# A change to a kernel

A Trainium2 kernel in raw Bass. Each change is traced through the code before it is run; then its result is given, and at the end why.

## The inputs

From the reference program:

~~~python
D_MODEL = 1024
BATCH = 1
SEQ = 512
DEPTH = 2
CHUNK = 64
MEM_LEN = 256
EPS = 1e-6
NEG_INF = -1e30
A_Q_HEADS = 8
A_KV_HEADS = 2
A_HEAD_DIM = 64
A_WINDOW = 128
A_WIN_CHUNKS = A_WINDOW // CHUNK
A_WIDTH = A_Q_HEADS * A_HEAD_DIM
B_HEADS = 4
B_KEY_DIM = 128
B_VAL_DIM = 128
B_WIDTH = B_HEADS * B_VAL_DIM
ROT_BASE = 10000.0
C_WIDTH = D_MODEL
C_CONV = 3
X_HEADS = 4
X_HEAD_DIM = D_MODEL // X_HEADS
EVEN_SPLITS = (A_WIDTH,
               A_KV_HEADS * A_HEAD_DIM,
               A_KV_HEADS * A_HEAD_DIM,
               A_WIDTH,
               B_HEADS * B_KEY_DIM,
               B_HEADS * B_KEY_DIM,
               B_WIDTH,
               B_WIDTH)
EVEN_IN = sum(EVEN_SPLITS)
EVEN_SPLIT_POINTS = tuple(int(p) for p in np.cumsum(EVEN_SPLITS)[:-1])
MIX_WIDTH = A_WIDTH + B_WIDTH
ODD_IN = 4 * C_WIDTH
N_EVEN = (DEPTH + 1) // 2
N_ODD = DEPTH // 2
DEPTH_2 = 1
POOL_WINDOWS = (2, 4, 8, 16)
POOL_GROUPS = 4
POOL_GROUP_DIM = D_MODEL // 8
MLA_HEADS = 8
def setup_inputs(seed=0):
    out = dict(first_inputs(seed))
    for name, value in second_inputs(seed + 1).items():
        if name != "x":
            out[name + "_2"] = value
    return out
def setup_inputs(seed=0):
    import zlib
    import numpy as np
    out = dict(_drawn_inputs(seed))
    spreads = {}
    factors = {'e_norm': 3.01,
     'e_sink': 64.0,
     'o_norm': 2.917,
     'o_conv_b': 3.846,
     'c_norm': 8.0,
     'c_mem_norm': 8.0,
     'gate_b_2': 6.28,
     'q_norm_g_2': 5.214,
     'kv_norm_g_2': 5.827,
     'mem_norm_g_2': 8.0,
     'b_router_group_2': 64.0,
     'b_router_expert_2': 31.384,
     'pool_scale_2': 8.0,
     'ffn_norm_g_2': 4.813}
    for name, (base, spread) in spreads.items():
        noise = np.random.default_rng([zlib.crc32(name.encode()), seed]).standard_normal(out[name].shape)
        drawn = base * np.exp(spread * noise) if base else spread * noise
        out[name] = __import__('jax').numpy.asarray(drawn.astype(out[name].dtype))
    for name, factor in factors.items():
        out[name] = (out[name] * factor).astype(out[name].dtype)
    return out
~~~

## The kernel

This version passes the check below. Parts that the changes do not touch are left out, as marked.

~~~python
from contextlib import ExitStack
import numpy as np
import concourse.bass as bass
from concourse import mybir
F32 = mybir.dt.float32
F32R = mybir.dt.float32r
I32 = mybir.dt.int32
ALU = mybir.AluOpType
ACT = mybir.ActivationFunctionType
AX = mybir.AxisListType
P = 128
T = 512
TT = T // P
D = 1024
KT = D // P
# ... lines 16 to 20 left out
RING = 3
BANKS = 4
EXPERTS, GROUPS, FFN = 32, 4, 256
EPG = EXPERTS // GROUPS
SLOTS = 64
PAIRS = EXPERTS // 2
QUADS = EXPERTS // 4
ROUNDS = T // SLOTS
VECTORS = {}
# ... lines 30 to 37 left out
STREAM = [
# ... lines 39 to 51 left out
    ("g_pool", 12, 16, "each"), ("xq", 4, 4, "each"), ("g_mem", 12, 16, "each"),
    ("w_out", 8, 8, "each"),
]
UNIT0, ACC0, RELEASE = {}, {}, []
_u = _a = _used = 0
for _name, _n, _accs, _ends in STREAM:
    UNIT0[_name], ACC0[_name] = _u, _a
    for _i in range(_n):
        if _name in ("g_pool", "g_mem"):
# ... lines 61 to 63 left out
        if _ends == "each" or _i == _n - 1:
            RELEASE.append(("full", _done))
# ... lines 66 to 70 left out
UNITS = _u
UNITS_PADDED = -(-UNITS // RING) * RING
def build(nc, stream, x_in, mem_in, mem2_in, vectors, tables, decay, window, causal, pool_edge, positions, ident_in,
          router_w, router_b, iota_in, slot_in, before_in, w_gu, w_dn, out):
    ctx = ExitStack()
    with ctx:
        def sb(name, shape, dt=F32):
# ... lines 78 to 91 stand in the diff
        arena = sb("arena", [P, 11264])
        sumsq = sb("sumsq", [P, T])
        RB = sb("RB", [P, T])
        RBm = sb("RBm", [P, MEM])
        sq = sb("sq", [P, 2, T])
        ident = sb("ident", [P, P])
        ones = sb("ones", [P, P])
        vec = sb("vec", [P, N_VECTORS])
        root = sb("root", [P, 4])
        rc = sb("rc", [P, 4])
        rcm = sb("rcm", [P, 4])
        rck = sb("rck", [P, 4])
        eps = sb("eps", [P, 1])
        mx = sb("mx", [P, 4, 2])
        nb = sb("nb", [P, 4, 2])
        den = sb("den", [P, 4, 2])
# ... lines 108 to 113 stand in the diff
        S = ps("S", [P, 2, T])
        TR = ps("TR", [P, T])
        O = ps("O", [P, T])
        def V(name, j):
            return vec[:, VECTORS[name][0] + j:VECTORS[name][0] + j + 1]
        def A(lo, *shape):
            n = int(np.prod(shape))
            v = arena[:, lo:lo + n]
            if len(shape) == 2:
                v = v.rearrange("p (a b) -> p a b", a=shape[0])
            return v
# ... lines 125 to 128 left out
        landed = [sem(f"unit_landed{i}") for i in range(RING)]
        high = sem("unit_high")
        low = sem("unit_low")
        used = sem("unit_used")
        full = sem("acc_full")
        evac = sem("acc_evacuated")
# ... lines 135 to 144 left out
        y_ready = sem("y_ready")
# ... lines 146 to 180 left out
        rt_e = sem("router_exp")
        tm_full = sem("by_token_full")
        tm_hi = sem("by_token_high")
        tm_lo = sem("by_token_low")
        rk_land = sem("rank_tables_landed")
        m_ready = sem("assigned_ready")
        rk_full = sem("rank_full")
        flag = sem("overflow_known")
        ex_gu = [sem(f"expert_gu{i}") for i in range(2)]
        ex_dn = [sem(f"expert_down{i}") for i in range(2)]
        sel_done = sem("select_ready")
        wsel_done = sem("weighted_ready")
        ws_ready = sem("slot_weight_ready")
        slots_up = sem("slots_moved")
        ga_full = sem("gathered")
        xg_a = sem("gathered_copied_a")
        xg_d = sem("gathered_copied_d")
        st_full = sem("select_t_full")
        st_ready = sem("select_t_ready")
# ... lines 200 to 209 stand in the diff
        sc_full = sem("scattered")
        x_add = sem("moe_added")
        moe_end = sem("moe_end")
        fin = sem("final_tiles")
        stored = sem("out_stored")
# ... lines 215 to 219 left out
        for i, (name, n, w, split) in enumerate(NORMS):
# ... lines 221 to 223 left out
        YB = {}
        n = 0
        for name, k in (("swa", 4), ("ret", 4), ("conv", 8), ("pooled", 4), ("merged", 8)):
            YB[name] = n
# ... lines 228 to 230 left out
        for name, k in (("swa", 4), ("ret", 4), ("conv", 8), ("pooled", 4), ("y_pool", 4), ("merged", 8)):
            YL[name] = n
            n += k
        SU = {}
# ... lines 235 to 253 left out
        bq, bk = U[:, 0:4, :], U[:, 4:8, :]
        Umem = U[:, 0:4, :].rearrange("p a (b c) -> p (a b) c", c=MEM)
        xk, xv = A(0, KT, MEM), A(2048, 2, D)
# ... lines 257 to 267 left out
        qn, kn = U[:, 0:4, :], U[:, 4:8, :]
# ... lines 269 to 273 left out
        k2t, v2t = A(5120, 4, MEM), A(6144, 2, T)
        P2, PT2 = A(0, 2, T), A(1024, 4, T)
        rw = A(0, KT, 36)
        r_b, r_iota = A(288, 36), A(324, 32)
        r_lg = A(356, 4, 36)
# ... lines 279 to 288 stand in the diff
        wslot = A(10752, 2)
        count_max, overflow = A(10756, 1), A(10757, 1).bitcast(I32)
        counts = A(10760, EXPERTS)
        tok_hi = xa_hi[:, :, :].rearrange("p (t a) c -> p t (a c)", t=TT)
        tok_lo = xa_lo[:, :, :].rearrange("p (t a) c -> p t (a c)", t=TT)
        sel = yb_hi[:, 0:4, :].rearrange("p a b -> p (a b)")[:, 0:TT * 2 * P].rearrange("p (t s) -> p t s", t=TT)
        wsel = U[:, 6:8, :].rearrange("p a b -> p (a b)").rearrange("p (t s) -> p t s", t=TT)
        sel_t = [yb_hi[:, 4 + i, :] for i in range(2)]
# ... lines 297 to 305 stand in the diff
            return u % 4
        def score(u, lo, hi):
            first = ACC0["e_ag"] + u // TT if u < SU["x0"] else 0
            return S[:, at(u), lo:hi] if at(u) < 2 else G[:, (first + at(u)) % BANKS, lo:hi]
        def prob(probs, u, lo, hi):
            return probs[:, at(u), lo:hi] if at(u) < 2 else sq[:, at(u) - 2, lo:hi]
        def ret_o(h):
            return O[:, :] if h % 2 == 0 else TR[:, :]
        def ret_sums(h):
            return G[:, (ACC0["e_bg"] + h + 2) % BANKS, :]
        def x_o(j):
            return O[:, :] if j < 4 or j % 2 == 0 else TR[:, :]
        block = ctx.enter_context(nc.Block())
        @block.sync
        def _(sp):
            sp.dma_start(vec[:, :], vectors).then_inc(vec_land, 16)
            sp.dma_start(w_ring[:, 0, :], stream[0]).then_inc(landed[0], 16)
            for f in range(KT):
                sp.dma_start(X[:, f, :], x_in[:, f, :]).then_inc(x_land[f], 16)
            sp.dma_start(ident[:, :], ident_in).then_inc(boot, 16)
            sp.dma_start(cosT, tables[0]).then_inc(boot, 16)
            sp.dma_start(sinT, tables[1]).then_inc(boot, 16)
            sp.dma_start(RBm[:, :], window).then_inc(boot, 16)
            for n in range(1, RING):
                sp.dma_start(w_ring[:, n, :], stream[n]).then_inc(landed[n], 16)
            with sp.Fori(1, UNITS_PADDED // RING) as r:
                for s in range(RING):
                    sp.wait_ge(low, r * RING + (s + 1 - RING))
# ... lines 334 to 361 stand in the diff
            sp.wait_ge(stored, 16 * KT)
        @block.gpsimd
        def _(pool):
            nc.gpsimd.memset(ones[:, :], 1.0).then_inc(consts, 1)
            nc.gpsimd.memset(eps[:, :], EPS).then_inc(consts, 1)
            def lows(first, last):
                with pool.Fori(first // RING, last // RING) as r:
                    for s in range(RING):
                        pool.wait_ge(high, r * RING + (s + 1))
# ... lines 371 to 390 stand in the diff
            state = {"high": 0}
            def highs_through(n):
                while state["high"] <= min(n, UNITS_PADDED - 1):
                    m = state["high"]
                    act.wait_ge(landed[m % RING], 16 * (m // RING + 1))
                    if m >= RING:
                        kind, value = RELEASE[m - RING]
                        act.wait_ge(full if kind == "full" else used, value)
                    nc.scalar.activation(hi_ring[:, m % RING, :], w_ring[:, m % RING, :], ACT.Copy).then_inc(high, 1)
                    state["high"] += 1
            def unit_done(name, i):
                highs_through(UNIT0[name] + i + RING)
            def norm_tile(name, f, src, gain, dst, ready):
# ... lines 404 to 410 left out
                if split:
                    nc.scalar.activation(dst, src, ACT.Identity, scale=gain).then_inc(xhi, 1)
            def norm_root(name, width):
                i, _, _, n, w, _ = NB[name]
                act.wait_ge(col_full, i + 1)
                nc.scalar.activation(root[:, 0:w // P], O[:, 0:w // P], ACT.Sqrt, bias=eps[:, :],
                                     scale=1.0 / width).then_inc(col_root, 1)
            def exps(u, heads, width, scale, probs, sink=False):
# ... lines 419 to 421 left out
                for h in range(heads):
                    i = nc.scalar.activation(prob(probs, u, h * width, (h + 1) * width),
                                             score(u, h * width, (h + 1) * width), ACT.Exp,
                                             bias=nb[:, at(u), h:h + 1], scale=scale,
                                             accum_out=den[:, at(u), h:h + 1])
                if sink:
                    i = nc.scalar.activation(esnk[:, at(u), 0:heads], snk[:, at(u), 0:heads], ACT.Exp)
                i.then_inc(s_exp, 1)
            def copy_t(u, dst, width, shape=None):
                act.wait_ge(t_full, u + 1)
                src = TR[:, 0:width]
                if shape:
                    src = src.rearrange("p (a b) -> p a b", b=P)
                nc.scalar.activation(dst, src, ACT.Copy).then_inc(pt_ready, 1)
            def high_of(ready, src, dst):
                act.wait_ge(*ready)
                nc.scalar.activation(dst, src, ACT.Copy).then_inc(y_high, 1)
            def gate(acc, g, logits, result, func, bias=0.0):
                act.wait_ge(evac, acc + 1)
                nc.scalar.activation(result[:, g % 2, :], logits[:, g % 2, :], func, bias=bias).then_inc(gate_done, 1)
# ... lines 442 to 471 left out
            def ret_finish(h):
                act.wait_ge(rsum, h + 1)
                nc.scalar.activation(ret_root, ret_sums(h), ACT.Sqrt, bias=eps[:, :], scale=1.0 / P).then_inc(rroot, 1)
# ... lines 475 to 584 left out
            for g in range(4):
                high_of((y_ready, YB["pooled"] + g + 1), p_y32[:, g % 2, :], yb_hi[:, g, :])
# ... lines 587 to 590 left out
            for g in range(4):
                high_of((evac, ACC0["pool_w"] + g + 1), p_y32[:, g % 2, :], yb_hi[:, 4 + g, :])
# ... lines 593 to 606 left out
            for u in range(8):
# ... lines 608 to 611 left out
                if t == TT - 1:
                    for e in range(2):
                        j = 2 * hp + e
                        high_of((o_full, OB["x2"] + j + 1), O[:, :], yb_hi[:, j, :])
            branch("g_mem", GB["mem"], "gate_b2")
# ... lines 617 to 619 left out
            act.wait_ge(full, ACC0["g_mem"] + 16)
            for f in range(KT):
                high_of((y_ready, YB["merged"] + f + 1), U[:, f, :], xa_hi[:, f, :])
            act.dma_start(slot_id, slot_in).then_inc(rk_land, 16)
            act.dma_start(before, before_in).then_inc(rk_land, 16)
            residual("w_out", "ffn", None)
            act.wait_ge(rt_sum, 1)
            nc.scalar.activation(r_by_expert[0:36, :], S[0:36, 1, :], ACT.Copy).then_inc(rt_copy, 1)
            norm_root("ffn", D)
            act.wait_ge(rt_d, 1)
            nc.scalar.activation(r_t[0][:, :, 0:4], r_t[0][:, :, 0:4], ACT.Exp).then_inc(rt_e, 1)
            act.wait_ge(rt_d, 2)
            nc.scalar.activation(r_s[9], r_s[8], ACT.Exp).then_inc(rt_e, 1)
            for i in range(2 * TT):
# ... lines 634 to 674 stand in the diff
                quad(first + (QUADS - 1), more=False)
            round_of(0)
            act.wait_ge(flag, 1)
            with act.If(act.value_load(overflow[0:1, 0:1]) > 0):
                with act.Fori(1, ROUNDS) as rd:
                    round_of(rd)
            for f in range(KT):
                norm_tile("f2", f, X[:, f, :], None, None, (moe_end, 1))
            norm_root("f2", D)
        @block.vector
        def _(dve):
# ... lines 686 to 688 left out
            def note(ins):
                ins.then_inc(dve_order, 1)
                state["n"] += 1
            def settle():
                dve.wait_ge(dve_order, state["n"])
            def do(ins):
                note(ins)
                settle()
            def norm_tile(name, f, src, gain, hi, lo):
                i, base, sbase, n, w, split = NB[name]
                if split:
                    dve.wait_ge(xhi, sbase + f + 1)
                    nc.vector.scalar_tensor_tensor(lo, src, gain, hi, ALU.mult, ALU.subtract).then_inc(xlo, 1)
# ... lines 702 to 710 left out
            def norm_cols(name, dst):
# ... lines 712 to 714 left out
                for t in range(w // P):
                    ins = nc.vector.tensor_scalar(sq[:, 0, t * P:(t + 1) * P], ident[:, :], dst[:, t:t + 1], None,
                                                  ALU.mult)
                    if t < w // P - 1:
                        note(ins)
# ... lines 720 to 728 left out
            def take(a):
                dve.wait_ge(full, a + 1)
            def scaled(a, dst, by, w=T):
                take(a)
                nc.vector.tensor_tensor(dst, G[:, a % BANKS, 0:w], by, ALU.mult).then_inc(evac, 1)
            def by_token(a, dst, col):
                take(a)
                nc.vector.tensor_scalar(dst, G[:, a % BANKS, 0:T], col, None, ALU.mult).then_inc(evac, 1)
            def rotate_pair(a, heads, cos, sin):
# ... lines 738 to 741 left out
                nc.vector.tensor_tensor(rot4[:, 3, :], pB, cos, ALU.mult).then_inc(evac, 1)
                settle()
                dve.wait_ge(evac, a + 1)
# ... lines 745 to 750 left out
                ins.then_inc(evac, 1)
                settle()
                dve.wait_ge(evac, a + 2)
# ... lines 754 to 758 left out
            def maxima(u, heads, width, scale, mask=None, mask_at=0, sink=None):
                dve.wait_ge(s_full, u + 1)
                s = score(u, 0, heads * width).rearrange("p (h w) -> p h w", h=heads)
                if mask is not None:
                    for h in range(heads):
                        part = score(u, h * width + mask_at, (h + 1) * width)
# ... lines 765 to 770 left out
                else:
# ... lines 772 to 774 left out
                    nc.vector.tensor_tensor(snk[:, at(u), 0:heads], sink, mx[:, at(u), 0:heads],
                                            ALU.subtract).then_inc(s_max, 1)
                    settle()
            def normalise(u, heads, width, probs, sink=False):
# ... lines 779 to 783 left out
                for h in range(heads):
                    part = prob(probs, u, h * width, (h + 1) * width)
# ... lines 786 to 790 left out
            def low_of(src, hi, lo, signal):
                yl["high"] += 1
                dve.wait_ge(y_high, yl["high"])
                nc.vector.tensor_tensor(lo, src, hi, ALU.subtract).then_inc(signal, 1)
# ... lines 795 to 807 left out
            nc.vector.tensor_tensor(ak[64:P, 1, :], G[64:P, a % BANKS, :], RB[64:P, :], ALU.mult).then_inc(evac, 1)
# ... lines 809 to 821 left out
            ins.then_inc(evac, 1)
# ... lines 823 to 833 left out
            for u in range(16):
# ... lines 835 to 843 left out
                if t == TT - 1:
                    dve.wait_ge(gate_done, g + 1)
                    dve.wait_ge(o_full, j + 1)
                    nc.vector.tensor_tensor(e_y32[:, j % 2, :], O[:, :], e_gs[:, g % 2, :],
                                            ALU.mult).then_inc(y_ready, 1)
            swa_low(3)
            dve.wait_ge(decay_land, 16)
            def ret_y(h):
# ... lines 852 to 856 left out
                nc.vector.tensor_tensor(e_y32[:, h % 2, :], e_y32[:, h % 2, :], e_gs[:, g % 2, :],
                                        ALU.mult).then_inc(y_ready, 1)
# ... lines 859 to 880 left out
            def residual(stage, norm, gain, beside=None, also=None):
                tiles = 0
                for f in range(KT):
# ... lines 884 to 887 left out
                    nc.vector.tensor_tensor(X[:, f, :], X[:, f, :], G[:, a % BANKS, :], ALU.add).then_inc(evac, 1)
# ... lines 889 to 926 left out
            for f in range(KT):
# ... lines 928 to 931 left out
                dve.wait_ge(evac, a + 3)
# ... lines 933 to 940 left out
                nc.vector.tensor_tensor(c_y32[:, f % 2, :], c_cv, c_gs[:, g % 2, :], ALU.mult).then_inc(y_ready, 1)
# ... lines 942 to 990 left out
            nc.vector.tensor_copy(krope[0:64, 0, :], b_tmp[0:64, :]).then_inc(evac, 1)
            nc.vector.tensor_copy(krope[64:P, 1, :], b_tmp[64:P, :]).then_inc(evac, 1)
            dve.wait_ge(evac, a + 2)
# ... lines 994 to 996 left out
            for half in range(2):
# ... lines 998 to 1005 left out
                for e in range(2):
                    a = ACC0[f"uq{half}"] + 4 + 2 * e
                    take(a + 1)
                    nc.vector.tensor_tensor(sq[:, 0, :], G[:, a % BANKS, :], cosq, ALU.mult).then_inc(evac, 1)
                    do(nc.vector.tensor_tensor(sq[:, 1, :], G[:, (a + 1) % BANKS, :], sinq, ALU.mult))
                    dve.wait_ge(evac, a + 1)
                    nc.vector.tensor_tensor(qrope[:, e, :], sq[:, 0, :], sq[:, 1, :], ALU.add).then_inc(evac, 1)
                    dve.wait_ge(evac, a + 2)
# ... lines 1014 to 1027 left out
            for f in range(KT):
# ... lines 1029 to 1033 left out
                nc.vector.tensor_tensor(U[:, f, :], G[:, (a + 1) % BANKS, :], b_gs[:, g % 2, :],
                                        ALU.mult).then_inc(evac, 1)
# ... lines 1036 to 1042 left out
            for g in range(4):
                a = ACC0["pool"] + g
                scaled(a, pu[:, 16:16 + T], RB[:, :])
                dve.wait_ge(evac, a + 1)
# ... lines 1047 to 1056 left out
                nc.vector.tensor_tensor(y[:, 0:16], y[:, 0:16], pu[:, 16:32], ALU.subtract).then_inc(y_ready, 1)
# ... lines 1058 to 1062 left out
            for g in range(4):
                a = ACC0["pool_w"] + g
                take(a)
                nc.vector.tensor_scalar(p_y32[:, g % 2, :], G[:, a % BANKS, :], V("pool_scale", g), None,
                                        ALU.mult).then_inc(evac, 1)
                low_of(p_y32[:, g % 2, :], yb_hi[:, 4 + g, :], yb_lo[:, 4 + g, :], y_low)
            def branch(stage, g0, last=False):
                for f in range(0, KT, 2):
# ... lines 1071 to 1073 left out
                    for e in range(2):
                        dve.wait_ge(gate_done, g0 + f + e + 1)
                        take(a + 2 + e)
                        nc.vector.tensor_tensor(b_tmp, G[:, (a + 2 + e) % BANKS, :], b_gs[:, (g0 + f + e) % 2, :],
                                                ALU.mult).then_inc(evac, 1)
                        dve.wait_ge(evac, a + 3 + e)
                        ins = nc.vector.tensor_tensor(U[:, f + e, :], U[:, f + e, :], b_tmp, ALU.add)
                        if last:
                            ins.then_inc(y_ready, 1)
                            dve.wait_ge(y_ready, YB["merged"] + f + e + 1)
# ... lines 1084 to 1104 left out
            dve.wait_ge(y_low, YL["merged"] + KT)
            def router_input(f):
                dve.wait_ge(evac, ACC0["w_out"] + f + 1)
                nc.vector.tensor_scalar(U[:, f, :], X[:, f, :], V("ffn", f), None, ALU.mult).then_inc(rt_in, 1)
# ... lines 1109 to 1129 left out
            nc.vector.tensor_tensor(r_t[0][:, :, 0:GROUPS], lg, spread(r_s[0], GROUPS), ALU.subtract).then_inc(rt_d, 1)
# ... lines 1131 to 1134 left out
            for t in range(TT):
                note(nc.vector.tensor_tensor(r_t[3][:, t, :].rearrange("p (g e) -> p g e", g=GROUPS),
# ... lines 1137 to 1142 left out
            nc.vector.tensor_tensor(r_s[8], r_s[6], r_s[4], ALU.subtract).then_inc(rt_d, 1)
            nc.vector.tensor_tensor(r_t[6], r_t[4], r_t[5], ALU.add).then_inc(m_ready, 1)
            for f in range(KT):
                nc.vector.tensor_tensor(U[:, f, :], U[:, f, :], RB[:, :], ALU.mult).then_inc(h2_ready, 1)
# ... lines 1147 to 1151 left out
            note(nc.vector.memset(earlier[:, 0, :], 0.0))
# ... lines 1153 to 1155 left out
            note(nc.vector.tensor_tensor(r_t[2][:, 0, :], earlier[:, 3, :], of_tile[:, 3, :], ALU.add))
            do(nc.vector.tensor_tensor(rank, in_tile, earlier, ALU.add))
            do(nc.vector.scalar_tensor_tensor(rank, rank, 1.0, r_t[6], ALU.add, ALU.mult))
            note(nc.vector.tensor_scalar(rank, rank, -1.0, None, ALU.add))
            do(nc.vector.tensor_reduce(count_max, r_t[2][:, 0, :], AX.X, ALU.max))
            do(nc.vector.tensor_scalar(overflow, count_max, SLOTS + 0.5, None, ALU.is_gt))
# ... lines 1162 to 1167 left out
            do(nc.vector.tensor_tensor(r_t[5], r_t[5], spread(r_s[13], EXPERTS), ALU.mult))
            nc.vector.tensor_tensor(wc, r_t[4], r_t[5], ALU.add).then_inc(flag, 1)
            dve.wait_ge(flag, 1)
            dve.wait_ge(rk_land, 32)
            for i in range(2 * TT):
                dve.wait_ge(tm_hi, i + 1)
# ... lines 1174 to 1181 stand in the diff
                ids = slot_id[:, 0:SLOTS].unsqueeze(1).unsqueeze(1).broadcast_to([P, TT, 4, SLOTS])
                places = rank[:, :, bass.ds(r * 4, 4)].unsqueeze(3).broadcast_to([P, TT, 4, SLOTS])
                nc.vector.tensor_tensor(sel.rearrange("p t (e s) -> p t e s", e=4), places, ids,
                                        ALU.is_equal).then_inc(sel_done, 1)
                dve.wait_ge(sel_done, it + 1)
                weights = wc[:, :, bass.ds(r * 4, 4)].unsqueeze(3).broadcast_to([P, TT, 4, SLOTS])
                nc.vector.tensor_tensor(wsel.rearrange("p t (e s) -> p t e s", e=4),
                                        sel.bitcast(F32).rearrange("p t (e s) -> p t e s", e=4), weights,
                                        ALU.mult).then_inc(wsel_done, 1)
            def gathered(it):
                for b in range(2, 4):
                    dve.wait_ge(ga_full, it * 4 + (b + 1))
                    nc.vector.tensor_copy(xg[:, 2 * b:2 * b + 2, :], G[:, b, :].rearrange("p (a b) -> p a b", b=2 * P)
                                          ).then_inc(xg_d, 1)
            def add(it, first, last):
                for f in range(first, last):
                    dve.wait_ge(sc_full, it * KT + (f + 1))
                    dve.wait_ge(x_add, it * KT + (f + 1))
                    nc.vector.tensor_tensor(X[:, f, :], X[:, f, :], S[:, f % 2, :], ALU.add).then_inc(x_add, 1)
# ... lines 1201 to 1214 stand in the diff
                        nc.vector.scalar_tensor_tensor(ys_lo[:, c, :], G[:, c, :], wslot[:, p:p + 1],
                                                       ys_hi[:, c, :], ALU.mult, ALU.subtract).then_inc(ys_l, 1)
                hidden(0)
                if before:
                    add(it - 1, 4, KT)
                for p in range(2):
                    dve.wait_ge(st_full, it * 2 + (p + 1))
                    nc.vector.tensor_scalar(sel_t[p], G[:, 2 + p, :], 0.0, None, ALU.is_gt).then_inc(st_ready, 1)
# ... lines 1223 to 1231 stand in the diff
                    gathered(it + 1)
                add(it, 2, 4)
            def round_of(rd):
                first = rd * QUADS
                select(first, 0)
                gathered(first)
                quad(first, 0, before=False)
                with dve.Fori(1, QUADS - 1) as r:
                    quad(r + first, r)
                quad(first + (QUADS - 1), QUADS - 1, more=False)
                add(first + (QUADS - 1), 4, KT)
            round_of(0)
            with dve.If(dve.value_load(overflow[0:1, 0:1]) > 0):
                with dve.Fori(1, ROUNDS) as rd:
                    dve.wait_ge(sel_done, rd * QUADS)
                    nc.vector.tensor_scalar(slot_id, slot_id, float(SLOTS), None, ALU.add).then_inc(slots_up, 1)
                    dve.wait_ge(slots_up, rd)
                    round_of(rd)
# ... lines 1250 to 1253 left out
            for f in range(KT):
                nc.vector.scalar_tensor_tensor(U[:, f, :], X[:, f, :], V("final2", f), RB[:, :], ALU.mult,
                                               ALU.mult).then_inc(fin, 1)
        @block.tensor
        def _(pe):
            pe.wait_ge(consts, 2)
            def mm(*args, **kw):
                return nc.tensor.matmul(*args, **kw)
            def three(out_ap, n, cols, hi, lo, first, last, weights_move=False):
                wh, wl = hi_ring[:, n % RING, cols], lo_ring[:, n % RING, cols]
                for i, (w, x) in enumerate(((wh, hi), (wh, lo), (wl, hi))):
                    a, b = (x, w) if weights_move else (w, x)
                    ins = mm(out_ap, a, b, start=first and i == 0, stop=last and i == 2)
                return ins
            def bank_free(a):
                if a >= BANKS:
                    pe.wait_ge(evac, a - BANKS + 1)
            def unit_ready(n):
                pe.wait_ge(low, n + 1)
            def tile(name, i, hi, lo, w=T, acc=None, k0=0, k=KT, part=0, ready=None):
# ... lines 1274 to 1283 left out
                ins.then_inc(full, 1)
            def wide(name, units, tiles, hi, lo, k0=0, k=KT):
# ... lines 1286 to 1289 left out
                for i in range(units):
                    n = UNIT0[name] + i
                    unit_ready(n)
                    for t in range(tiles):
# ... lines 1294 to 1298 left out
                        if i == units - 1:
                            ins.then_inc(full, 1)
# ... lines 1301 to 1308 left out
            def norm_bc(name):
                i, _, _, _, w, _ = NB[name]
                pe.wait_ge(diag, i + 1)
                mm(TR[:, 0:w], ones[:, :], sq[:, 0, 0:w], start=True, stop=True).then_inc(bc_full, 1)
# ... lines 1313 to 1326 left out
            def scores_free(u):
                if u >= 4:
                    pe.wait_ge(s_exp, u - 2 if u < SU["x0"] and at(u) == 2 else u - 3)
# ... lines 1330 to 1349 left out
            ins.then_inc(full, 1)
# ... lines 1351 to 1360 left out
            def swa_values(u):
                j, t = divmod(u, TT)
                pe.wait_ge(pt_ready, u + 1)
                if t == 0 and j:
                    pe.wait_ge(y_ready, j)
# ... lines 1366 to 1373 left out
            pe.wait_ge(evac, ACC0["e_bv"] + 4)
# ... lines 1375 to 1391 left out
            def ret_sum(h):
                bank_free(ACC0["e_bg"] + h + 2)
                pe.wait_ge(rsq, h + 1)
                mm(ret_sums(h), ones[:, :], sq[:, 0, :], start=True, stop=True).then_inc(rsum, 1)
# ... lines 1396 to 1398 left out
            for h in range(4):
# ... lines 1400 to 1404 left out
                pe.wait_ge(y_ready, (4, 4, 5, 6)[h])
# ... lines 1406 to 1425 left out
            def cross(i, norm_name):
# ... lines 1427 to 1436 left out
                pe.wait_ge(evac, ACC0[f"q{i}"] + KT)
# ... lines 1438 to 1493 left out
            for half in range(2):
# ... lines 1495 to 1497 left out
                for j in range(8):
# ... lines 1499 to 1510 left out
                    ins.then_inc(full, 1)
                pe.wait_ge(evac, ACC0[f"uq{half}"] + 8)
                def scores(u):
# ... lines 1514 to 1519 left out
                    mm(s, qrope[:, hh // 2, q], krope[:, hh % 2, 0:w], start=False, stop=True).then_inc(s_full, 1)
# ... lines 1521 to 1561 left out
            pe.wait_ge(evac, ACC0["xq"] + 4)
# ... lines 1563 to 1597 left out
                tile("w_out", f, xa_hi, xa_lo, ready=(lambda kk: (y_low, YL["merged"] + kk + 1)) if f == 0 else None)
# ... lines 1599 to 1604 left out
            for t in range(TT):
                ins = nc.tensor.transpose(S[:, 0, t * 36:(t + 1) * 36], r_by_expert[0:36, t * P:(t + 1) * P],
                                          ident[0:36, 0:36])
# ... lines 1608 to 1612 left out
            mm(S[:, 1, 0:P], before, assigned, start=True, stop=True)
            mm(S[:, 1, P:2 * P], ones[:, :], assigned, start=True, stop=True).then_inc(rk_full, 1)
            for i in range(2 * TT):
# ... lines 1616 to 1618 left out
                for q in range(4):
                    pe.wait_ge(h2_ready, 4 * c + q + 1)
                    ins = nc.tensor.transpose(G[:, i % BANKS, q * P:(q + 1) * P], U[:, 4 * c + q, t * P:(t + 1) * P],
                                              ident[:, :])
                ins.then_inc(tm_full, 1)
            pe.wait_ge(tm_lo, 2 * TT)
            pe.wait_ge(flag, 1)
            def gather(it, half, first=False):
                pe.wait_ge(sel_done, it + 1)
                for f in range(4 * half, 4 * half + 4):
                    if f % 2 == 0 and not first:
                        pe.wait_ge(ys_l, it * 4 + (f // 2 - 3))
                    for t in range(TT):
                        for i, part in enumerate((tok_hi, tok_lo)):
                            ins = mm(G[:, f // 2, (f % 2) * 2 * P:(f % 2 + 1) * 2 * P],
                                     part[:, t, f * P:(f + 1) * P], sel[:, t, :],
# ... lines 1635 to 1637 left out
            def scatter(it, first, last):
                for p in range(2):
                    pe.wait_ge(ys_l, it * 4 + (2 * p + first // 4 + 1))
                for f in range(first, last):
                    pe.wait_ge(x_add, it * KT + (KT + f - 1))
                    for p in range(2):
                        for i, part in enumerate((ys_hi, ys_lo)):
                            ins = mm(S[:, f % 2, :], part[:, 2 * p + f // 4, (f % 4) * P:(f % 4 + 1) * P], sel_t[p],
                                     start=p == 0 and i == 0, stop=p == 1 and i == 1)
                    ins.then_inc(sc_full, 1)
# ... lines 1648 to 1672 stand in the diff
                gate_up(it, 0)
                if before:
                    scatter(it - 1, 4, KT)
                pe.wait_ge(wsel_done, it + 1)
                for p in range(2):
                    for t in range(TT):
# ... lines 1679 to 1691 stand in the diff
                scatter(it, 2, 4)
            def round_of(rd):
                first = rd * QUADS
                for half in range(2):
                    gather(first, half, first=isinstance(rd, int))
                quad(first, before=False)
                with pe.Fori(1, QUADS - 1) as r:
                    quad(r + first)
                quad(first + (QUADS - 1), more=False)
                scatter(first + (QUADS - 1), 4, KT)
            round_of(0)
            with pe.If(pe.value_load(overflow[0:1, 0:1]) > 0):
                with pe.Fori(1, ROUNDS) as rd:
                    round_of(rd)
            norm("f2")
def blocks(w):
    k = w.shape[0] // P
    return w.reshape(k, P, w.shape[1]).transpose(1, 0, 2).reshape(P, k * w.shape[1])
def units(w, n=P):
    return [blocks(w[:, c:c + n])[:, i:i + D] for c in range(0, w.shape[1], n)
            for i in range(0, w.shape[0] // P * n, D)]
def lay_out_stream(i):
# ... lines 1714 to 1717 left out
    def paired(w):
        return w.reshape(D, 2, 4, 64).transpose(0, 2, 1, 3).reshape(D, 512)
    def halves(w):
        return w.reshape(D, 2, 2, 2, 64).transpose(0, 1, 3, 2, 4).reshape(D, 512)
# ... lines 1722 to 1725 left out
    w_out = i["e_w_out"][0]
    ya = w_out[0:512].reshape(2, 4, 64, D).transpose(1, 0, 2, 3).reshape(512, D)
    out += units(np.concatenate([ya, w_out[512:]], axis=0))
    def cross(n):
        r = units(i["c_wkv"][n][:, 0:D]) + units(i["c_wkv"][n][:, D:], T)
        return r + units(i["c_wq"][n]) + units(i["c_wo"][n])
    out += cross(0)
    parts = [units(w) for w in split(i["o_w_in"][0], (D,) * 4)]
    for f in range(KT):
        out += [p[f] for p in parts]
    out += units(i["o_w_out"][0])
    out += cross(1)
    pool, qd, kvd, kr, xq, g0, g1, g2 = split(i["w_in_2"][0], (512, 384, 256, 64, 512, D, D, D))
# ... lines 1739 to 1772 left out
def lay_out_vectors(i):
# ... lines 1774 to 1782 left out
    parts = [cols(c[name]) for name in VECTORS if name in c]
# ... lines 1784 to 1786 left out
    parts.append(np.tile(inv, 4).reshape(P, 1))
    parts.append(np.tile(np.repeat(np.array([-1, 1], np.float32), 32), 2).reshape(P, 1))
    return np.concatenate(parts, axis=1)
# ... lines 1790 to 1807 left out
def kernel(**inputs):
# ... lines 1809 to 1833 left out
    args = [nc.dram_tensor(f"in_{k}_dram", v.shape, mybir.dt.from_np(v.dtype), kind="ExternalInput").ap() for k, v in arrays.items()]
# ... lines 1835 to 1843 left out
~~~

## The check

Each version is built for the chip and then run in the instruction-level simulator with its race detector on. The run must end, and the outputs must be finite and agree with the reference within bounds. A version can fail by a data race, a semaphore race, a deadlock, NaN or inf, wrong values, a read of memory that it has not written, or a refusal by the build. The simulator fills memory that was never written with NaN and refuses most reads of bytes that still belong to an earlier tile. The race detector takes semaphore waits and drains, with what follows from them, as order. Queue order serves between TensorE's matmuls and transposes, except in the row-tile case below; on another engine it does not order a compute instruction's write after an earlier compute instruction's read, whatever the distance. It also counts as data races, when nothing orders them, two engines on one PSUM bank and 32-partition quadrant, reads included; two matmuls from different row tiles of one tiling mode into one bank and quadrant; and two Pool instructions in which different Q7 cores both read or both write the same 16 partitions, the cores being counted from each operand's start partition. A wait on an engine's compute instruction covers its earlier compute instructions. Most reads of SBUF or PSUM bytes last written under another tensor's name are refused, padding included.

## Change 1, to the kernel above

~~~diff
--- before.py
+++ after.py
@@ -78,14 +78,10 @@
             return ctx.enter_context(nc.sbuf_tensor(name, shape, dt))
         def sem(name):
             return ctx.enter_context(nc.semaphore(name))
-        w_ring = sb("w_ring", [P, RING, D])
-        hi_ring = sb("hi_ring", [P, RING, D], F32R)
-        lo_ring = sb("lo_ring", [P, RING, D], F32R)
         X = sb("X", [P, KT, T])
         xa_hi = sb("xa_hi", [P, KT, T], F32R)
         xa_lo = sb("xa_lo", [P, KT, T], F32R)
         yb_hi = sb("yb_hi", [P, KT, T], F32R)
-        yb_lo = sb("yb_lo", [P, KT, T], F32R)
         cm_hi = sb("cm_hi", [P, 5 * T], F32R)
         cm_lo = sb("cm_lo", [P, 5 * T], F32R)
         U = sb("U", [P, KT, T])
@@ -108,6 +104,16 @@
         snk = sb("snk", [P, 4, 2])
         esnk = sb("esnk", [P, 4, 2])
         rcp = sb("rcp", [P, 4, 2])
+        before_experts = ExitStack()
+        def early(name, shape, dt=F32):
+            return before_experts.enter_context(nc.sbuf_tensor(name, shape, dt))
+        w_ring = early("w_ring", [P, RING, D])
+        hi_ring = early("hi_ring", [P, RING, D], F32R)
+        lo_ring = early("lo_ring", [P, RING, D], F32R)
+        yb_lo = early("yb_lo", [P, KT, T], F32R)
+        before_experts.close()
+        ex_rings = sb("ex_rings", [P, 3 * RING * D])
+        ex_low = sb("ex_low", [P, KT * T])
         def ps(name, shape):
             return ctx.enter_context(nc.psum_tensor(name, shape, F32))
         G = ps("G", [P, BANKS, T])
@@ -200,10 +206,8 @@
         gu_full = sem("gate_up_full")
         eh_silu = sem("expert_silu")
         a_ready = sem("hidden_ready")
-        hid_h = sem("hidden_high")
-        hid_l = sem("hidden_low")
-        dn_high = sem("down_weights_high")
-        dn_low = sem("down_weights_low")
+        ht_full = sem("hidden_t_full")
+        ht_ready = sem("hidden_t_ready")
         dn_full = sem("down_full")
         ys_h = sem("result_high")
         ys_l = sem("result_low")
@@ -279,10 +283,9 @@
         r_t = [A(512 + 128 * i, 4, 32) for i in range(8)]
         r_s = [A(1536 + 4 * i, 4) for i in range(16)]
         r_by_expert = A(2048, T)
-        gu_w = [A(4096, KT, 512), A(0, KT, 512)]
-        dn_w = [A(8192, 2, D), w_ring[:, 0:2, :]]
-        dn_hi = [hi_ring[:, 0:2, :], lo_ring[:, 0:2, :]]
-        dn_lo = [yb_lo[:, 4 * e:4 * e + 4, :].rearrange("p (j a) c -> p j (a c)", j=2) for e in range(2)]
+        gu_w = [[A(4096, KT, 512), ex_low[:, :].rearrange("p (k n) -> p k n", k=KT)],
+                [A(0, KT, 512), ex_rings[:, 0:KT * 512].rearrange("p (k n) -> p k n", k=KT)]]
+        dn_w = [A(8192, 2, D), ex_rings[:, 4096:4096 + 2 * D].rearrange("p (j n) -> p j n", j=2)]
         rank, wc = A(10240, 4, EXPERTS), A(10368, 4, EXPERTS)
         slot_id = A(10496, P)
         before = A(10624, P)
@@ -297,9 +300,8 @@
         ys_hi = mem_hi.rearrange("p a b -> p (a b)").rearrange("p (a b) -> p a b", b=T)
         ys_lo = mem_lo.rearrange("p a b -> p (a b)").rearrange("p (a b) -> p a b", b=T)
         xg = U[:, 0:4, :].rearrange("p a (b c) -> p (a b) c", c=2 * P)
-        hid = [U[:, 4 + i, :].rearrange("p (j e s) -> p j e s", j=2, e=2) for i in range(2)]
-        hid_hi = yb_hi[:, 6, :].rearrange("p (j e s) -> p j e s", j=2, e=2)
-        hid_lo = yb_hi[:, 7, :].rearrange("p (j e s) -> p j e s", j=2, e=2)
+        hid = [U[:, 4, i * FFN:(i + 1) * FFN] for i in range(2)]
+        hid_t = [U[:, 5, i * 2 * P:(i + 1) * 2 * P] for i in range(2)]
         silu_g = [RB[:, 0:2 * P], RB[:, 2 * P:4 * P]]
         pair_bank = (O, TR)
         def at(u):
@@ -334,28 +336,41 @@
                     sp.dma_start(w_ring[:, s, :],
                                  stream[bass.ds(r * RING + s, 1)].rearrange("a p n -> (a p) n")
                                  ).then_inc(landed[s], 16)
-            sp.wait_ge(evac, ACC0["g_mem"] + 16)
-            sp.dma_start(gu_w[0], w_gu[0]).then_inc(ex_gu[0], 16)
-            sp.dma_start(dn_w[0], w_dn[0]).then_inc(ex_dn[0], 16)
+            def gate_up_load(e, parity, weights):
+                sp.dma_start(gu_w[parity][e], weights).then_inc(ex_gu[e], 16)
+            def down_load(e, weights):
+                sp.dma_start(dn_w[e], weights).then_inc(ex_dn[e], 16)
+            sp.wait_ge(y_ready, YB["merged"] + KT)
+            gate_up_load(0, 0, w_gu[0])
+            gate_up_load(1, 0, w_gu[1])
+            down_load(0, w_dn[0])
             sp.wait_ge(low, UNITS_PADDED)
-            sp.dma_start(dn_w[1], w_dn[1]).then_inc(ex_dn[1], 16)
+            sp.wait_ge(full, ACC0["w_out"] + KT)
+            down_load(1, w_dn[1])
+            gate_up_load(1, 1, w_gu[3])
             sp.wait_ge(flag, 1)
-            sp.dma_start(gu_w[1], w_gu[1]).then_inc(ex_gu[1], 16)
-            def pair_loads(it, r):
+            gate_up_load(0, 1, w_gu[2])
+            def gate_up_loads(pair, parity, r):
+                sp.wait_ge(gu_full, pair - 1)
                 for e in range(2):
-                    sp.wait_ge(gu_full, it * 2 + (e - 1))
-                    sp.dma_start(gu_w[e], w_gu[bass.ds(r * 2 + e, 1)].rearrange("a p k n -> (a p) k n")
-                                 ).then_inc(ex_gu[e], 16)
+                    gate_up_load(e, parity, w_gu[bass.ds(r * 2 + e, 1)].rearrange("a p k n -> (a p) k n"))
+            def down_loads(pair, r):
+                sp.wait_ge(dn_full, pair * 2)
                 for e in range(2):
-                    sp.wait_ge(dn_low, it * 4 + (2 * e - 2))
-                    sp.dma_start(dn_w[e], w_dn[bass.ds(r * 2 + e, 1)].rearrange("a p k n -> (a p) k n")
-                                 ).then_inc(ex_dn[e], 16)
-            with sp.Fori(1, PAIRS) as r:
-                pair_loads(r, r)
+                    down_load(e, w_dn[bass.ds(r * 2 + e, 1)].rearrange("a p k n -> (a p) k n"))
+            with sp.Fori(0, PAIRS // 2 - 1) as q:
+                for i in range(2):
+                    gate_up_loads(q * 2 + (i + 2), i, q * 2 + (i + 2))
+                    down_loads(q * 2 + (i + 1), q * 2 + (i + 1))
+            sp.wait_ge(dn_full, (PAIRS - 1) * 2)
+            for e in range(2):
+                down_load(e, w_dn[2 * (PAIRS - 1) + e])
             with sp.If(sp.value_load(overflow[0:1, 0:1]) > 0):
                 with sp.Fori(1, ROUNDS) as rd:
-                    with sp.Fori(0, PAIRS) as r:
-                        pair_loads(rd * PAIRS + r, r)
+                    with sp.Fori(0, PAIRS // 2) as q:
+                        for i in range(2):
+                            gate_up_loads(rd * PAIRS + q * 2 + i, i, q * 2 + i)
+                            down_loads(rd * PAIRS + q * 2 + i, q * 2 + i)
             for f in range(KT):
                 sp.wait_ge(fin, f + 1)
                 sp.dma_start(out[:, f, :], U[:, f, :]).then_inc(stored, 16)
@@ -371,20 +386,6 @@
                         nc.gpsimd.tensor_tensor(lo_ring[:, s, :], w_ring[:, s, :], hi_ring[:, s, :],
                                                 ALU.subtract).then_inc(low, 1)
             lows(0, UNITS_PADDED)
-            def down_lows(it):
-                for p in range(2):
-                    for e in range(2):
-                        for j in range(2):
-                            pool.wait_ge(dn_high, it * 8 + (4 * p + 2 * e + j + 1))
-                            nc.gpsimd.tensor_tensor(dn_lo[e][:, j, :], dn_w[e][:, j, :], dn_hi[e][:, j, :],
-                                                    ALU.subtract).then_inc(dn_low, 1)
-            with pool.Fori(0, QUADS) as r:
-                down_lows(r)
-            pool.wait_ge(flag, 1)
-            with pool.If(pool.value_load(overflow[0:1, 0:1]) > 0):
-                with pool.Fori(1, ROUNDS) as rd:
-                    with pool.Fori(0, QUADS) as r:
-                        down_lows(rd * QUADS + r)
         @block.scalar
         def _(act):
             act.wait_ge(consts, 2)
@@ -634,41 +635,35 @@
                 act.wait_ge(tm_full, i + 1)
                 t, c = divmod(i, 2)
                 nc.scalar.activation(tok_hi[:, t, c * T:(c + 1) * T], G[:, i % BANKS, :], ACT.Copy).then_inc(tm_hi, 1)
-            act.wait_ge(low, UNITS_PADDED)
-            def down_highs(it, p):
-                for e in range(2):
-                    act.wait_ge(ex_dn[e], it * 32 + 16 * (p + 1))
-                    for j in range(2):
-                        nc.scalar.activation(dn_hi[e][:, j, :], dn_w[e][:, j, :], ACT.Copy).then_inc(dn_high, 1)
             def gathered(it):
                 for b in range(2):
                     act.wait_ge(ga_full, it * 4 + (b + 1))
                     nc.scalar.activation(xg[:, 2 * b:2 * b + 2, :], G[:, b, :].rearrange("p (a b) -> p a b", b=2 * P),
                                          ACT.Copy).then_inc(xg_a, 1)
             def quad(it, more=True):
-                def hidden(p):
-                    act.wait_ge(gu_full, it * 4 + (2 * p + 2))
-                    nc.scalar.activation(silu_g[p], pair_bank[p][:, 0:2 * P], ACT.Silu).then_inc(eh_silu, 1)
-                    act.wait_ge(a_ready, it * 4 + (2 * p + 2))
-                    nc.scalar.activation(hid_hi, hid[p], ACT.Copy).then_inc(hid_h, 1)
-                def results(p):
-                    for c in range(2):
-                        act.wait_ge(dn_full, it * 4 + (2 * p + c + 1))
-                        nc.scalar.activation(ys_hi[:, 2 * p + c, :], G[:, 2 * p + c, :], ACT.Copy,
-                                             scale=wslot[:, p:p + 1]).then_inc(ys_h, 1)
-                hidden(0)
+                def silu(p):
+                    act.wait_ge(gu_full, it * 2 + (p + 1))
+                    nc.scalar.activation(silu_g[p], pair_bank[p][:, 0:FFN], ACT.Silu).then_inc(eh_silu, 1)
+                def hidden_t(p):
+                    act.wait_ge(ht_full, it * 2 + (p + 1))
+                    nc.scalar.activation(hid_t[p], pair_bank[p][:, 0:2 * P], ACT.Copy).then_inc(ht_ready, 1)
+                def result(c):
+                    act.wait_ge(dn_full, it * 4 + (c + 1))
+                    nc.scalar.activation(ys_hi[:, c, :], G[:, c, :], ACT.Copy,
+                                         scale=wslot[:, c // 2:c // 2 + 1]).then_inc(ys_h, 1)
+                silu(0)
+                hidden_t(0)
+                silu(1)
                 act.wait_ge(ws_ready, it * 2 + 2)
-                results(0)
-                down_highs(it, 1)
-                hidden(1)
+                result(0)
+                hidden_t(1)
+                result(1)
+                result(2)
+                result(3)
                 if more:
                     gathered(it + 1)
-                results(1)
-                if more:
-                    down_highs(it + 1, 0)
             def round_of(rd):
                 first = rd * QUADS
-                down_highs(first, 0)
                 gathered(first)
                 with act.Fori(0, QUADS - 1) as r:
                     quad(r + first)
@@ -1174,8 +1169,6 @@
                 t, c = divmod(i, 2)
                 nc.vector.tensor_tensor(tok_lo[:, t, c * T:(c + 1) * T], G[:, i % BANKS, :],
                                         tok_hi[:, t, c * T:(c + 1) * T], ALU.subtract).then_inc(tm_lo, 1)
-            note(nc.vector.memset(hid[0], 0.0))
-            do(nc.vector.memset(hid[1], 0.0))
             nc.vector.memset(counts[:, 0:1], 0.0).then_inc(x_add, KT)
             dve.wait_ge(x_add, KT)
             def select(it, r):
@@ -1201,14 +1194,8 @@
             def quad(it, r, before=True, more=True):
                 def hidden(p):
                     dve.wait_ge(eh_silu, it * 2 + (p + 1))
-                    for e in range(2):
-                        s = slice(e * SLOTS, (e + 1) * SLOTS)
-                        g = silu_g[p].rearrange("p (j s) -> p j s", j=2)[:, :, s]
-                        u = pair_bank[p][:, 2 * P:4 * P].rearrange("p (j s) -> p j s", j=2)[:, :, s]
-                        nc.vector.tensor_tensor(hid[p][:, :, e, s], g, u, ALU.mult).then_inc(a_ready, 1)
-                    dve.wait_ge(a_ready, it * 4 + (2 * p + 2))
-                    dve.wait_ge(hid_h, it * 2 + (p + 1))
-                    nc.vector.tensor_tensor(hid_lo, hid[p], hid_hi, ALU.subtract).then_inc(hid_l, 1)
+                    nc.vector.tensor_tensor(hid[p], silu_g[p], pair_bank[p][:, FFN:2 * FFN],
+                                            ALU.mult).then_inc(a_ready, 1)
                 def results(p):
                     for c in range(2 * p, 2 * p + 2):
                         dve.wait_ge(ys_h, it * 4 + (c + 1))
@@ -1223,9 +1210,9 @@
                     nc.vector.tensor_reduce(wslot[:, p:p + 1], G[:, 2 + p, :], AX.X, ALU.add).then_inc(ws_ready, 1)
                 if more:
                     select(it + 1, r + 1)
+                hidden(1)
                 dve.wait_ge(ws_ready, it * 2 + 2)
                 results(0)
-                hidden(1)
                 results(1)
                 add(it, 0, 2)
                 if more:
@@ -1648,25 +1635,29 @@
             def gate_up(it, p):
                 for e in range(2):
                     pe.wait_ge(ex_gu[e], it * 32 + 16 * (p + 1))
-                    for part in range(2):
-                        for j in range(2):
-                            c, at = part * FFN + j * P, (part * 2 + j) * P + e * SLOTS
-                            for k in range(KT):
-                                ins = mm(pair_bank[p][:, at:at + SLOTS], gu_w[e][:, k, c:c + P],
-                                         xg[:, k, (2 * p + e) * SLOTS:(2 * p + e + 1) * SLOTS],
-                                         start=k == 0, stop=k == KT - 1)
-                    ins.then_inc(gu_full, 1)
-            def down(it, p):
-                pe.wait_ge(hid_l, it * 2 + (p + 1))
-                pe.wait_ge(dn_low, it * 8 + (4 * p + 4))
-                for c in range(2):
+                for k in range(KT):
                     for e in range(2):
-                        for j in range(2):
-                            parts = ((hid_hi, dn_hi[e]), (hid_hi, dn_lo[e]), (hid_lo, dn_hi[e]))
-                            for i, (h, w) in enumerate(parts):
-                                ins = mm(G[:, 2 * p + c, :], h[:, j, e, :], w[:, j, c * T:(c + 1) * T],
-                                         start=e == 0 and j == 0 and i == 0, stop=e == 1 and j == 1 and i == 2)
-                    ins.then_inc(dn_full, 1)
+                        s = (2 * p + e) * SLOTS
+                        ins = mm(pair_bank[p][e * SLOTS:(e + 1) * SLOTS, :], xg[:, k, s:s + SLOTS],
+                                 gu_w[p][e][:, k, :], start=k == 0, stop=k == KT - 1)
+                ins.then_inc(gu_full, 1)
+            def hidden_t(it, p):
+                pe.wait_ge(a_ready, it * 2 + (p + 1))
+                for j in range(2):
+                    ins = nc.tensor.transpose(pair_bank[p][:, j * P:(j + 1) * P], hid[p][:, j * P:(j + 1) * P],
+                                              ident[:, :])
+                ins.then_inc(ht_full, 1)
+            def down(it, p, c):
+                if c == 0:
+                    pe.wait_ge(ht_ready, it * 2 + (p + 1))
+                    for e in range(2):
+                        pe.wait_ge(ex_dn[e], it * 32 + 16 * (p + 1))
+                for j in range(2):
+                    for e in range(2):
+                        s = j * P + e * SLOTS
+                        ins = mm(G[e * SLOTS:(e + 1) * SLOTS, 2 * p + c, :], hid_t[p][:, s:s + SLOTS],
+                                 dn_w[e][:, j, c * T:(c + 1) * T], start=j == 0, stop=j == 1)
+                ins.then_inc(dn_full, 1)
             def quad(it, before=True, more=True):
                 pe.wait_ge(xg_a, it * 2 + 2)
                 pe.wait_ge(xg_d, it * 2 + 2)
@@ -1679,13 +1670,17 @@
                         ins = nc.tensor.transpose(G[:, 2 + p, t * P:(t + 1) * P], wsel[:, t, p * P:(p + 1) * P],
                                                   ident[:, :])
                     ins.then_inc(st_full, 1)
-                down(it, 0)
+                hidden_t(it, 0)
                 gate_up(it, 1)
+                down(it, 0, 0)
+                hidden_t(it, 1)
+                down(it, 0, 1)
+                pe.wait_ge(st_ready, it * 2 + 2)
+                pe.wait_ge(ws_ready, it * 2 + 2)
+                down(it, 1, 0)
+                down(it, 1, 1)
                 if more:
                     gather(it + 1, 0)
-                pe.wait_ge(st_ready, it * 2 + 2)
-                pe.wait_ge(ws_ready, it * 2 + 2)
-                down(it, 1)
                 scatter(it, 0, 2)
                 if more:
                     gather(it + 1, 1)
~~~

### Trace

1. Hunks in order.
- Allocation: `w_ring`, `hi_ring`, `lo_ring`, `yb_lo` move to a second stack, which is closed. `ex_rings` [P, 9216] and `ex_low` [P, 4096] follow.
- Semaphores: `hid_h`, `hid_l`, `dn_high`, `dn_low` go. `ht_full`, `ht_ready` come.
- Views: `gu_w` becomes two parities by two experts, and `dn_w[1]` moves to `ex_rings`.
- `hid`, `hid_t` now sit in U rows 4 and 5.
- SP: new preloads and loops on `ex_gu`, `ex_dn`, gated by `gu_full`, `dn_full`.
- Pool: `down_lows` removed.
- ACT: `down_highs` removed; `silu`, `hidden_t`, `result` added.
- DVE: memsets of `hid` removed; one product per pair; `hidden(1)` moved before `results(0)`.
- PE: gate_up writes [slots, 512] in two column halves; transposes added; down is plain F32.

2. Sizes. The three rings are 3·1024 floats each, 9216 together, exactly `ex_rings`; `yb_lo` is 8·512 = 4096, exactly `ex_low`. The views of `ex_rings` use 0:4096 and 4096:6144. Closing the inner stack pops the newest tensors, so no net space is added. Everything read in the new names is first filled by a DMA under those names.

3. Is `ex_low` written while PE still reads `yb_lo`? SP waits `sp.wait_ge(y_ready, YB["merged"] + KT)`, 20 + 8 = 28. DVE's last such increment follows `take(a + 2 + e)` for the final accumulator of g_mem, so the PE matmuls up to it are complete. The w_out tiles use `xa_hi, xa_lo`. This wait also comes after the last read of `b_tmp`, later than the old `evac` wait. No overlap there.

4. Are the rings idle before `ex_rings` is written? `sp.wait_ge(low, UNITS_PADDED)` covers Pool's reads and, through `high`, ACT's reads and writes. `sp.wait_ge(full, ACC0["w_out"] + KT)` covers PE's reads of the last units. The removed `act.wait_ge(low, UNITS_PADDED)` protected only ACT's own write into `hi_ring`, which is gone. Load (0,1) into A(0..4095) still follows `flag`, as the old load there did, and `flag` comes from the op that writes `wc` after the router scratch is consumed.

5. PE legality. `pair_bank[p][e*64:(e+1)*64, :]` is 64 output partitions at 0 or 64, N = 512 F32, one bank. K is the full 128, so these are column tiles, not row tiles. The Trainium skill's PSUM page says `first_mm` clears bits per quadrant, so interleaving e=0 (quadrants 0,1) with e=1 (2,3) loses nothing. Down has the same form. The transposes are F32 with an F32 identity. All legal.

6. Values. Columns 0:256 are gate and 256:512 up, so `hid[p]` is [slot, 256]. Transposed block j holds [ffn row, slot], and down takes `hid_t[p][:, j*128+e*64 : +64]` against `dn_w[e][:, j, ...]`. The sum over j starts and stops correctly. All 128 slot rows are written, so removing the memsets leaves nothing unwritten.

7. PSUM and buffer reuse, it = 0. `hidden_t(0,0)` overwrites O after `a_ready` ≥ 1, which follows `eh_silu` and DVE's read. gate_up(1,0) reuses O after down waited `ht_ready`. Down writes banks 0,1 after `xg_a`, `xg_d` were awaited, and banks 2,3 after `st_ready` ≥ 2 and `ws_ready` ≥ 2. gather(1) on bank 0 waits `ys_l` ≥ 1·4 + (0−3) = 1, on bank 1 ≥ 2, on banks 2 and 3 ≥ 3 and 4. `ys_hi` is rewritten only after a `dn_full` that PE raises after the earlier scatter. Ordered throughout.

8. Deadlock? ACT: silu(0), hidden_t(0), silu(1), result(0), hidden_t(1). PE: hidden_t(0), gate_up(1), down(0,0), hidden_t(1), down(0,1), down(1,·). result(0) needs `dn_full` 1, which PE gives before needing anything from ACT's hidden_t(1). PE's hidden_t(1) needs `a_ready` 2, which DVE gives after select, and select needs `st_full`, issued earlier. Moving `hidden(1)` ahead of `results(0)` removes a possible cycle rather than adding one. No cycle.

9. SP counts. Pair 2 waits `gu_full` ≥ 1, so pair 0's parity is free; pair 15 waits ≥ 14. Down of pair 1 waits `dn_full` ≥ 2; down of pair 15 waits ≥ 30. Pair 16 in round 1 waits `gu_full` ≥ 15. No weight buffer is overwritten too early.

10. Is a load's completion identified? For `ex_dn[e]`, each next load waits `dn_full`, and PE waited `ex_dn` before that down, so only one is in flight. For `ex_gu[1]`, `gate_up_load(1, 0, w_gu[1])` is issued at `y_ready` 28, then `gate_up_load(1, 1, w_gu[3])` after `low` and `full`. Neither wait depends on the first load, and nothing between reads `ex_gu[1]`. PE's first use is `pe.wait_ge(ex_gu[e], it * 32 + 16 * (p + 1))`, that is ≥ 16, with 32 to come from two DMAs in flight. Either DMA's increments, or a mixture, can meet it.

11. Could issue order on SP rescue that? The Trainium skill's DMA page says completion is not FIFO per issuing engine, and that two DMAs in flight sharing one semaphore let the wait pass before the first has landed. Could the long gap serve? It is time, not an order. For `ex_gu[0]`, load (0,1) follows `flag` only, again with no tie to load (0,0).

12. Does it recur? Pair 2's load waits `gu_full` ≥ 1, which does not prove that pair 1's load landed. So the 32→48 increment may overlap 16→32 while PE waits for 32, and so on to pair 15. The old text had one outstanding load per semaphore: `sp.wait_ge(gu_full, it * 2 + (e - 1))` followed PE's wait on the previous load. That tie is lost with double buffering.

13. Weighing. Layout, arithmetic, PSUM and progress all close. The open fault is the shared `ex_gu[e]`: two DMAs outstanding, and an intermediate wait at 16, on every schedule the detector considers. A data race on `ex_low` would be its consequence, but the ambiguous wait comes first. The remaining doubt is whether the detector orders same-queue DMA increments. The forecast is a semaphore race.

Verdict before the run: it fails with a semaphore race (chance of passing: 20 in 100).

### Result

The version failed with a semaphore race.

~~~text
SemaphoreRace: PE (I-12190) waits for semaphore $171 expert_gu0 >= 16, which can be met by SP (I-104) (incremented it to 16) and also by SP (I-112) (incremented it to 32): on hardware the wait may pass after either.
~~~

## Trying a fix

Step 10 found it: the message's `expert_gu0 >= 16` is PE's first wait on `ex_gu[0]`; I-104 and I-112 are the loads of `w_gu[0]` and `w_gu[2]`. Each parity buffer needs its own count, because waiting between the loads would undo the double buffering.

~~~diff
--- before.py
+++ after.py
@@ -193,5 +193,5 @@
         rk_full = sem("rank_full")
         flag = sem("overflow_known")
-        ex_gu = [sem(f"expert_gu{i}") for i in range(2)]
+        ex_gu = [sem(f"expert_gu{i}") for i in range(4)]
         ex_dn = [sem(f"expert_down{i}") for i in range(2)]
         sel_done = sem("select_ready")
@@ -338,5 +338,5 @@
                                  ).then_inc(landed[s], 16)
             def gate_up_load(e, parity, weights):
-                sp.dma_start(gu_w[parity][e], weights).then_inc(ex_gu[e], 16)
+                sp.dma_start(gu_w[parity][e], weights).then_inc(ex_gu[2 * parity + e], 16)
             def down_load(e, weights):
                 sp.dma_start(dn_w[e], weights).then_inc(ex_dn[e], 16)
@@ -1635,5 +1635,5 @@
             def gate_up(it, p):
                 for e in range(2):
-                    pe.wait_ge(ex_gu[e], it * 32 + 16 * (p + 1))
+                    pe.wait_ge(ex_gu[2 * p + e], it * 16 + 16)
                 for k in range(KT):
                     for e in range(2):
~~~

Each semaphore now gets one load per quad, so PE waits for `it * 16 + 16`. The next load of that parity follows `gu_full` for the pair two earlier, hence PE's wait, in overflow rounds too. The change dropped four semaphores and added two, so two more restore the old number. The `ex_dn` counts already have this order. A data race in the aliased rings or the reordered PSUM work could have been hidden, but recounting finds none. Chance of passing: 87 in 100.

The patched version passed the check.

The pass confirms that one semaphore per expert and parity cures the fault; it adds no wait and gives up only two more semaphores. The patched version was not run on a chip. The cause's "waiting between the loads would undo the double buffering" is too strong: an SP wait for the earlier load's full count would order the increments and keep both buffers, giving up only the overlap of the two loads. No further place needs mending.

## Why change 1 failed

The Trainium skill's DMA page gives the rule: with two DMAs in flight on one semaphore, a wait can pass before the earlier one has landed. On a chip PE could read stale weights. Before the change, each later load of an expert waited on `gu_full` for that expert's previous gate_up, which PE raises only after waiting for the previous load.

The trace in hindsight. The forecast was right. Steps 10 and 11 decided it: step 10 worked the case on `ex_gu[1]`, and step 11 gave the pair on `ex_gu[0]` that the message names. Step 12's recurrence is sound.

The result settles step 13's doubt: issue order on SP's queue did not make the increments ordered for the detector. Step 3, on PE's last read of `yb_lo`, rests partly on left-out lines. Step 4 is false in one detail: the removed `act.wait_ge(low, UNITS_PADDED)` protected ACT's writes into `lo_ring` as well, since `dn_hi[1]` was `lo_ring[:, 0:2, :]`; those writes are gone too, so its conclusion holds. In step 8 the `st_full` wait stands in DVE's `quad` ahead of `select`, not in `select` itself; the order the step draws from it holds.

The step 10 fault on `ex_gu[1]` is also gone in the patched version.

To carry over. When a buffer filled by DMA is doubled, check that, where a wait counts the first load alone, no second load on its semaphore is issued before something has waited for the first. A gate on an event that follows neither such a wait nor anything else that shows the first load complete, such as `flag` here, is no proof that the earlier load landed.
